# A change to a kernel

A Trainium2 kernel in raw Bass. Each change is traced through the code before it is run; then its result is given, and at the end why.

## The inputs

From the reference program:

~~~python
D_MODEL = 1024
BATCH = 1
SEQ = 256
DEPTH = 2
GRID_W = 64
CTX_LEN = 256
HEAD_DIM = 64
ROPE_THETA = 10000.0
Q_BLOCK = 128
MLA_HEADS = 8
MLA_Q_RANK = 256
MLA_KV_RANK = 128
MLA_NOPE = 64
MLA_ROPE = 32
MLA_V = 64
SWA_HEADS = 8
SWA_KV_HEADS = 2
SWA_GROUP = SWA_HEADS // SWA_KV_HEADS
WINDOW = 128
DIFF_HEADS = D_MODEL // (2 * HEAD_DIM)
D_FF = 2816
ALPHA = (2 * DEPTH) ** 0.25
BETA = (8 * DEPTH) ** -0.25
LN_EPS = 1e-5
RMS_EPS = 1e-6
NEG_INF = -1e30
N_EVEN = (DEPTH + 1) // 2
N_ODD = DEPTH // 2
EVEN_Q_SIZES = (MLA_Q_RANK, SWA_HEADS * HEAD_DIM)
EVEN_KV_SIZES = (MLA_KV_RANK, MLA_ROPE, SWA_KV_HEADS * HEAD_DIM, SWA_KV_HEADS * HEAD_DIM)
EVEN_Q_COLS = sum(EVEN_Q_SIZES)
EVEN_IN = EVEN_Q_COLS + sum(EVEN_KV_SIZES)
EVEN_OUT = MLA_HEADS * MLA_V + SWA_HEADS * HEAD_DIM
DIFF_QK_COLS = DIFF_HEADS * 2 * HEAD_DIM
ODD_IN = 3 * DIFF_QK_COLS
ODD_OUT = DIFF_HEADS * 2 * HEAD_DIM
DEPTH_2 = 1
D_MIX = 2 * D_MODEL
D_SSD = D_MIX // 2
D_SC = D_MIX - D_SSD
CHUNK = 128
def setup_inputs(seed=0):
    out = dict(first_inputs(seed))
    for name, value in second_inputs(seed + 1).items():
        if name != "x":
            out[name + "_2"] = value
    return out
def setup_inputs(seed=0):
    import zlib
    import numpy as np
    out = dict(_drawn_inputs(seed))
    spreads = {}
    factors = {'b_mod': 4.126,
     'ffn_conv_b': 6.977,
     'mla_q_norm': 8.0,
     'mla_w_qb': 3.184,
     'mla_kv_norm': 8.0,
     'swa_sink': 8.0,
     'diff_lam_q1': 3.116,
     'diff_lam_k2': 5.614,
     'diff_subln_g': 35.689,
     'sc_norm_2': 3.288,
     'norm_ffn_2': 2.896,
     'router_group_b_2': 33.216,
     'router_expert_b_2': 3.875,
     'norm_final_2': 22.785}
    for name, (base, spread) in spreads.items():
        noise = np.random.default_rng([zlib.crc32(name.encode()), seed]).standard_normal(out[name].shape)
        drawn = base * np.exp(spread * noise) if base else spread * noise
        out[name] = __import__('jax').numpy.asarray(drawn.astype(out[name].dtype))
    for name, factor in factors.items():
        out[name] = (out[name] * factor).astype(out[name].dtype)
    return out
~~~

## The kernel

This version passes the check below. Parts that the changes do not touch are left out, as marked.

~~~python
import math
from contextlib import ExitStack
import numpy as np
import concourse.bass as bass
from concourse import mybir
F32 = mybir.dt.float32
F32R = mybir.dt.float32r
ALU = mybir.AluOpType
ACT = mybir.ActivationFunctionType
AX = mybir.AxisListType
D = 1024
F = 2816
NF = F // 128
S = 256
NT = 272
TOFF = [0, 16, 144]
TLEN = [16, 128, 128]
NE = 16
ALPHA = 4.0 ** 0.25
LAM_INIT = 0.8 - 0.6 * math.exp(-0.3)
NEG = -1e30
SLOTS = 3
SLOT = 2048
SPLITS = 3
ARENA = 16800
HALF = NF // 2
CAP = 128
def vec_layout():
    at, n = {}, 0
    for name, cols in (
            ("bmod0", 48), ("bmod1", 48),
            ("ln1g0", 8), ("ln1b0", 8), ("ln2g0", 8), ("ln2b0", 8),
            ("ln1g1", 8), ("ln1b1", 8), ("ln2g1", 8), ("ln2b1", 8),
            ("cw0", 66), ("cw1", 66), ("cb0", 22), ("cb1", 22),
            ("qnorm", 2), ("kvnorm", 1), ("subln", 1),
            ("nmix", 8), ("scw", 64), ("scb", 16), ("dskip", 8), ("ssdn", 8),
            ("shw", 24), ("shn", 8), ("nffn", 8), ("nfin", 8),
            ("dtb", 16), ("alog", 16), ("rb", 20), ("sink", 8), ("lam", 256),
            ("cond", 16), ("rw", 160), ("wdt", 128)):
        at[name] = (n, cols)
        n += cols
    return at, n
def const_layout():
    at, n = {}, 0
    for name, cols in (
            ("ident", 128), ("o1024", 128), ("o256", 128), ("o128", 128), ("blk64", 128),
            ("ones", 128), ("tri", 128), ("sfx", 128), ("r128", 128), ("r96", 128),
            ("maska", 128), ("maskb", 128),
            ("cos128", 256), ("sin128", 256), ("cos96", 256), ("sin96", 256),
            ("rank", 4), ("eps5", 1), ("eps6", 1), ("sel4", 2), ("slot", 128)):
        at[name] = (n, cols)
        n += cols
    return at, n
def rope_table(dim):
    row = np.repeat(np.arange(S // 64), 64).astype(np.float32)
    col = np.tile(np.arange(64), S // 64).astype(np.float32)
# ... lines 57 to 63 left out
def rope_perm(dim):
    q = dim // 4
    r = np.zeros((dim, dim), np.float32)
    for i in range(q):
        for b in (0, 2 * q):
            r[b + q + i, b + i] = -1.0
            r[b + i, b + q + i] = 1.0
    return r
def consts():
    at, n = const_layout()
    c = np.zeros((128, n), np.float32)
    def put(name, v):
        o, k = at[name]
        c[:v.shape[0], o:o + v.shape[1]] = v
    i = np.arange(128)
    put("ident", np.eye(128, dtype=np.float32))
    put("o1024", np.full((128, 128), 1 / 1024, np.float32))
    put("o256", np.full((128, 128), 1 / 256, np.float32))
    put("o128", np.full((128, 128), 1 / 128, np.float32))
    put("blk64", (i[:, None] // 64 == i[None, :] // 64).astype(np.float32) / 64)
    put("ones", np.ones((128, 128), np.float32))
    put("tri", (i[:, None] <= i[None, :]).astype(np.float32))
    put("sfx", (i[:, None] > i[None, :]).astype(np.float32))
    r128 = np.zeros((128, 128), np.float32)
    r128[:64, :64] = r128[64:, 64:] = rope_perm(64)
    put("r128", r128)
    r96 = np.zeros((128, 128), np.float32)
    r96[64:96, 64:96] = rope_perm(32)
    put("r96", r96)
    put("maska", np.where(i[None, :] <= i[:, None], 0, NEG).astype(np.float32))
    put("maskb", np.where(i[None, :] >= i[:, None], 0, NEG).astype(np.float32))
    c64, s64 = rope_table(64)
    put("cos128", np.concatenate([c64, c64]))
    put("sin128", np.concatenate([s64, s64]))
    c32, s32 = rope_table(32)
    put("cos96", np.concatenate([np.ones((64, S), np.float32), c32]))
    put("sin96", np.concatenate([np.zeros((64, S), np.float32), s32]))
    put("rank", np.tile(np.array([[4, 3, 2, 1]], np.float32), (128, 1)))
    put("sel4", np.array([[1, 0], [0, 1], [1, 0], [0, 1]], np.float32))
    put("slot", np.tile(np.where(i < CAP, i + 1, 0).astype(np.float32), (128, 1)))
    put("eps5", np.full((128, 1), 1e-5, np.float32))
    put("eps6", np.full((128, 1), 1e-6, np.float32))
    return c
QPERM = [h + 4 * k for h in range(4) for k in range(2)]
RAW = ("qb", "kvb")
def chunk_plan():
    p = [(("mod", 0, i), 2048) for i in range(8)]
    p += [(("abin", 0), 2048), (("abin", 1), 2048), (("abin", 2), 2048), (("abin", 3), 8 * 160), (("abin", 4), 2048)]
    p += [(("kvb", 0), 768)]
    for half in range(2):
        p += [(("qb", half), 768)] + [(("kvb", 1), 256)] * half
        p += [(("mod", 0, i), 2048) for i in range(8 + 8 * half, 16 + 8 * half)]
    p += [(("about", i), 2048) for i in range(4)]
    p += ffn_plan(0)
    p += [(("din", (4 + i) % 12), 2048) for i in range(12)]
    p += [(("dout", i), 2048) for i in range(4)]
    p += ffn_plan(1)
    p += [(("win", i), 2048) for i in range(24)]
    p += [(("wout", half, i), 2048) for half in (1, 0) for i in range(4)]
    for e in range(NE + 1):
        if e < NE:
            p += [((kind, e, i), 2048) for kind in ("eg", "eu") for i in range(2)]
        if e:
            p += [(("ed", e - 1, i), 2048) for i in range(2)]
    return p
def ffn_plan(l):
    p = []
    for half in range(2):
# ... lines 132 to 139 left out
def pack_k(w):
    k, m = w.shape
    return w.reshape(k // 128, 128, m).transpose(1, 0, 2).reshape(128, -1)
def host_chunk(x, key):
    kind = key[0]
    if kind == "mod":
        i, half = divmod(key[2], 2)
# ... lines 147 to 166 left out
        l, half, j = key[1:]
# ... lines 168 to 173 left out
    if kind == "win":
        w = x["w_in_2"][0]
        bch = w[:, 3088:].reshape(D, 3, 8, 128).transpose(0, 2, 1, 3).reshape(D, 3072)
        i = key[1]
        return pack_k(w[:, 256 * i:256 * i + 256] if i < 12 else bch[:, 256 * (i - 12):256 * (i - 12) + 256])
    if kind == "wout":
        half, i = key[1:]
        return pack_k(x["w_out_2"][0][1024 * half:1024 * half + 1024, 256 * i:256 * i + 256])
    if kind in ("eg", "eu"):
        w = x["expert_w_gate_2" if kind == "eg" else "expert_w_up_2"][0, key[1]]
        return pack_k(w[512 * key[2]:512 * key[2] + 512])
    if kind == "ed":
        return pack_k(x["expert_w_down_2"][0, key[1]][256 * key[2]:256 * key[2] + 256])
def host_vec(x):
    at, n = vec_layout()
    v = np.zeros((128, n), np.float32)
    def cols(a):
        return np.asarray(a).reshape(-1, 128).T
    def put(name, a):
        o, k = at[name]
        v[:, o:o + k] = a
    for l in range(2):
        put(f"bmod{l}", cols(x["b_mod"][l]))
        for nm in ("ln1", "ln2"):
            put(f"{nm}g{l}", cols(x[f"{nm}_g"][l]))
            put(f"{nm}b{l}", cols(x[f"{nm}_b"][l]))
        put(f"cw{l}", cols(x["ffn_conv_w"][l]))
        put(f"cb{l}", cols(x["ffn_conv_b"][l]))
    put("qnorm", cols(x["mla_q_norm"][0]))
    put("kvnorm", cols(x["mla_kv_norm"][0]))
    put("subln", cols(x["diff_subln_g"][0]))
    put("nmix", cols(x["norm_mix_2"][0]))
    put("scw", cols(x["ssd_conv_w_2"][0]))
    put("scb", cols(x["ssd_conv_b_2"][0]))
    put("dskip", cols(np.repeat(x["D_skip_2"][0], 64)))
    put("ssdn", cols(x["ssd_norm_2"][0]))
    put("shw", cols(x["sc_conv_w_2"][0]))
    put("shn", cols(x["sc_norm_2"][0]))
    put("nffn", cols(x["norm_ffn_2"][0]))
    put("nfin", cols(x["norm_final_2"]))
    put("dtb", x["dt_bias_2"][0][None])
    put("alog", x["A_log_2"][0][None])
    put("rb", np.concatenate([x["router_group_b_2"][0], x["router_expert_b_2"][0]])[None])
    put("sink", x["swa_sink"][0][None])
    put("lam", np.concatenate([x["diff_lam_q1"][0], x["diff_lam_k1"][0],
                               x["diff_lam_q2"][0], x["diff_lam_k2"][0]])[None])
    put("cond", np.stack([cols(x["c"][0]), cols(x["c_ctx"])], -1).reshape(128, 16))
    put("rw", pack_k(np.concatenate([x["router_group_w_2"][0], x["router_expert_w_2"][0]], 1)))
    put("wdt", pack_k(x["w_in_2"][0][:, 3072:3088]))
    return v
class Queue:
    def __init__(self, sem):
        self.sem, self.n, self.items, self.seen = sem, 0, [], {}
    def wait(self, *toks):
        for t in toks:
            if t is not None and self.seen.get(t[0].name, 0) < t[1]:
                self.seen[t[0].name] = t[1]
                self.items.append((None, t))
    def do(self, fn, *toks, sig=True):
        self.wait(*toks)
        if sig:
            self.n += 1
        self.items.append((fn, sig))
        return (self.sem, self.n) if sig else None
    @property
    def last(self):
        return (self.sem, self.n) if self.n else None
    def emit(self, eng, first=0, end=None):
        for fn, a in self.items[first:end]:
            if fn is None:
                eng.wait_ge(a[0], a[1])
            else:
                ins = fn(eng)
                if a:
                    ins.then_inc(self.sem, 1)
def build(nc, wts, xin, meta, vecs, csts, out):
    vat, nv = vec_layout()
    cat, ncst = const_layout()
    plan = chunk_plan()
    with ExitStack() as ctx:
        sb = lambda name, shape: ctx.enter_context(nc.sbuf_tensor(name, shape, F32))
        sem = lambda name: ctx.enter_context(nc.semaphore(name))
        ring = sb("ring", [128, SLOTS * SLOT])
        X = sb("X", [128, 8, 512])
        XF = X.rearrange("p a b -> p (a b)")
        HH, HL = (ctx.enter_context(nc.sbuf_tensor(n, [128, 16 * NT], F32R)) for n in ("HH", "HL"))
        WH, WL = (ctx.enter_context(nc.sbuf_tensor(n, [128, SPLITS * SLOT], F32R)) for n in ("WH", "WL"))
        csr = ctx.enter_context(nc.sbuf_tensor("csr", [128, 8, 4], F32R))
        base = nc.sbuf_base
        arena = sb("arena", [128, ARENA])
        PARTS = nc.alloc_sbuf_tensor_at("parts", [128, 2 * HALF * 512], F32R, offset=base)
        vec = sb("vec", [128, nv])
        cst = sb("cst", [128, ncst])
        modv = [sb(f"modv{l}", [128, 48, 2]) for l in range(2)]
        scond = sb("scond", [128, 8, 2])
        mrow = sb("mrow", [4, 512])
        fold = sb("fold", [128, 8, 8])
        lnc = sb("lnc", [128, 4, 8])
        small = sb("small", [128, 256])
        MT = sb("MT", [128, 128])
        flag = ctx.enter_context(nc.sbuf_tensor("flag", [128, 1], mybir.dt.int32))
        ps = ctx.enter_context(nc.psum_tensor("ps", [128, 8, 512], F32))
        pe, act, dve, pool = (Queue(sem(n)) for n in ("s_pe", "s_act", "s_dve", "s_pool"))
        s_w = [sem(f"s_w{i}") for i in range(SLOTS)]
        s_v, s_c, s_x, s_m, s_out = (sem(n) for n in ("s_v", "s_c", "s_x", "s_m", "s_out"))
        VEC, CST, XIN, META = (s_v, 16), (s_c, 16), (s_x, 16), (s_m, 16)
        def V(name, i=0, n=1):
            return vec[:, vat[name][0] + i:vat[name][0] + i + n]
        def C(name, n=None):
            return cst[:, cat[name][0]:cat[name][0] + (n or cat[name][1])]
        ident = C("ident")
        EPS5, EPS6 = C("eps5"), C("eps6")
# ... lines 286 to 288 left out
        def take(keep=False):
            while bank_at[0] % 8 in kept:
                bank_at[0] += 1
            b = bank_at[0] % 8
            bank_at[0] += 1
            if keep:
                kept.add(b)
            pe.wait(bank_free[b])
            return b
        def free(b, tok):
            kept.discard(b)
            bank_free[b] = tok
# ... lines 301 to 306 left out
        def landed(n):
            return (s_w[n % SLOTS], 16 * (n // SLOTS + 1))
        def raw(n):
            a = (n % SLOTS) * SLOT
            return ring[:, a:a + plan[n][1]]
# ... lines 312 to 321 left out
        def chunk(*key):
            n = chunk_at[0]
            assert plan[n][0] == key, (plan[n], key)
            chunk_at[0] += 1
            for i in range(n, min(n + SPLITS, len(plan))):
                if i not in split_of and plan[i][0][0] not in RAW:
                    q = split_at[0] - SPLITS
                    if q < 0 or q in split_free:
                        split_chunk(i)
            if key[0] in RAW:
                pe.wait(landed(n))
                return raw(n)
            pe.wait(split_tok[n])
            return split_of[n][1:]
        def chunk_done():
            n = chunk_at[0] - 1
            if plan[n][0][0] in RAW:
                slot_free[n] = pe.last
            else:
                split_free[split_of[n][0]] = pe.last
        def mm(o, lhsT, rhs, start, stop, *toks, sig=False):
            return pe.do(lambda e: e.matmul(o, lhsT, rhs, start=start, stop=stop), *toks, sig=sig)
        def mm3(o, w, cols, x, k, nk, *toks, sig=False):
            mm(o, w[0][:, cols], x[0], k == 0, False, *toks)
            mm(o, w[0][:, cols], x[1], False, False)
            return mm(o, w[1][:, cols], x[0], False, k == nk - 1, sig=sig)
        def tr(o, i, idn, *toks, sig=False):
            return pe.do(lambda e: e.transpose(o, i, idn), *toks, sig=sig)
        def A(o, i, f, *toks, **kw):
            return act.do(lambda e: e.activation(o, i, f, **kw), *toks)
        def TT(o, a, b, op, *toks):
            return dve.do(lambda e: e.tensor_tensor(o, a, b, op), *toks)
        def TS(o, a, s1, s2, op0, op1, *toks):
            if s2 is None:
                return dve.do(lambda e: e.tensor_scalar(o, a, s1, None, op0), *toks)
            return dve.do(lambda e: e.tensor_scalar(o, a, s1, s2, op0, op1), *toks)
        def STT(o, a, s, b, op0, op1, *toks):
            return dve.do(lambda e: e.scalar_tensor_tensor(out=o, in0=a, scalar=s, in1=b, op0=op0, op1=op1), *toks)
        def CP(o, a, *toks):
            return dve.do(lambda e: e.tensor_copy(o, a), *toks)
        def RMAX(o, a, *toks):
            return dve.do(lambda e: e.tensor_reduce(o, a, AX.X, ALU.max), *toks)
        def RECIP(o, a, *toks):
            return dve.do(lambda e: e.reciprocal(o, a), *toks)
        def split(dst, src, *toks):
            t = A(dst[0], src, ACT.Copy, *toks)
            return TT(dst[1], src, dst[0].bitcast(F32), ALU.subtract, t, *toks)
        def parts(n, width):
            h = lambda t, a: t[:, a:a + n * width].rearrange("p (a b) -> p a b", a=n)
            return h(HH, 0), h(HL, 0)
        def at(p, k, *cols):
            return tuple(t[(slice(None), k) + (cols or (slice(None),))] for t in p)
        top = [0]
        def area(*shape):
            n = int(np.prod(shape))
            a = arena[:, top[0]:top[0] + n]
            top[0] += n
            assert top[0] <= ARENA, top[0]
            if len(shape) == 1:
                return a
            if len(shape) == 2:
                return a.rearrange("p (a b) -> p a b", a=shape[0])
            return a.rearrange("p (a b c) -> p a b c", a=shape[0], b=shape[1])
        def new_phase():
            top[0] = 0
            now = [pe.last, act.last, dve.last, pool.last]
            for q in (pe, act, dve, pool):
                q.wait(*now)
        pe.wait(VEC, CST)
        act.wait(VEC, CST)
        dve.wait(VEC, CST)
        t_cond = A(scond.rearrange("p a b -> p (a b)"), V("cond", 0, 16), ACT.Silu)
        t_cond = A(csr[:, :, 0:2], scond[:, :, :], ACT.Copy, t_cond)
        t_cond = TT(csr[:, :, 2:4], scond[:, :, :], csr[:, :, 0:2].bitcast(F32), ALU.subtract, t_cond)
        mod_tok = {}
        mod_bank = [None]
        row_free = [None]
        def mod_chunk(l, i):
            i, half = divmod(i, 2)
            w = chunk("mod", l, 2 * i + half)
            if half == 0:
                mod_bank[0] = take(keep=True)
            b = mod_bank[0]
            for k in range(4):
                for p in range(2):
                    t = mm(ps[0:4, b, :], csr[:, 4 * half + k, :], w[p][:, 512 * k:512 * k + 512],
                           half == k == p == 0, half == 1 and k == 3 and p == 1, t_cond, sig=(k == 3 and p == 1))
            chunk_done()
            if half == 0:
                return
            t = A(mrow[:, :], ps[0:4, b, :], ACT.Copy, t, row_free[0])
            free(b, t)
            b = take()
            for m in range(4):
                t = mm(ps[:, b, 2 * m:2 * m + 2], mrow[0:4, 128 * m:128 * m + 128], C("sel4")[0:4, :], True, True, t,
                       sig=(m == 3))
            row_free[0] = t
            bm = V(f"bmod{l}", 4 * i, 4).unsqueeze(2).to_broadcast([128, 4, 2])
            o = modv[l][:, 4 * i:4 * i + 4, :]
            t = TT(o, ps[:, b, 0:8].rearrange("p (m s) -> p m s", s=2), bm, ALU.add, t)
            free(b, t)
            if i in (2, 3, 8, 9):
                t = TS(o, o, 1.0, None, ALU.add, None, t)
            mod_tok[l, i // 2] = t
        def halves(n):
            return ((0, 0, 256), (1, 256, 512)) if n == 512 else ((0, 0, 256),)
        def fold_mod(l, sc, sh, gname, bname, lg):
            t = None
            for s in range(2):
                TT(fold[:, s, :], V(f"{gname}{lg}", 0, 8), modv[l][:, sc:sc + 8, s], ALU.mult, mod_tok[l, sc // 8])
                t = TT(fold[:, 4 + s, :], V(f"{bname}{lg}", 0, 8), modv[l][:, sc:sc + 8, s], ALU.mult)
                t = TT(fold[:, 2 + s, :], fold[:, 4 + s, :], modv[l][:, sh:sh + 8, s], ALU.add, t, mod_tok[l, sh // 8])
            TS(lnc[:, 0, :], V(f"{gname}{lg}", 0, 8), ALPHA, None, ALU.mult, None)
            return TS(lnc[:, 1, :], V(f"{bname}{lg}", 0, 8), ALPHA, None, ALU.mult, None)
        def layer_norm(y, ytok, bm, mtok, n, hout, xout, gtok, lat_only=False):
            SQ, T8, U8 = area(3, n), area(8, n), area(3, n)
            RS, SD = area(n), area(n)
            sqf, uf = [None] * 3, [None] * 3
            bv = take(keep=True)
            for j in range(8):
                c = TT(y[:, j, :], y[:, j, :], ps[:, bm, 0:n], ALU.subtract, mtok)
                q = A(SQ[:, j % 3, :], y[:, j, :], ACT.Square, c, sqf[j % 3])
                v = mm(ps[:, bv, 0:n], C("o1024"), SQ[:, j % 3, :], j == 0, j == 7, q, sig=True)
                sqf[j % 3] = v
            free(bm, c)
            s = A(SD, ps[:, bv, 0:n], ACT.Sqrt, v, bias=EPS5, scale=1.0)
            free(bv, s)
            r = RECIP(RS, SD, s)
            htok, xtok = [], []
            if hout is None:
                for j in range(8):
                    t = STT(T8[:, j, :], y[:, j, :], V("ln2g1", j), RS, ALU.mult, ALU.mult, r)
                    xtok.append(A(xout[:, j, 16:NT], T8[:, j, :], ACT.Identity, t, bias=V("ln2b1", j), scale=1.0))
                return None, xtok
            for j in range(8):
                for s, a, e in halves(n):
                    t = STT(T8[:, j, a:e], y[:, j, a:e], fold[:, s, j:j + 1], RS[:, a:e], ALU.mult, ALU.mult, r, gtok)
                for s, a, e in halves(n):
                    t = A(hout[0][:, j, a:e], T8[:, j, a:e], ACT.Identity, t, bias=fold[:, 2 + s, j:j + 1], scale=1.0)
                for s, a, e in halves(n):
                    h = STT(hout[1][:, j, a:e], T8[:, j, a:e], fold[:, 2 + s, j:j + 1],
                            hout[0][:, j, a:e].bitcast(F32), ALU.add, ALU.subtract, t)
                htok.append(h)
            nx = 256 if lat_only else n
            pool.wait(r, htok[7])
            for j in range(8):
                u = U8[:, j % 3, 0:nx]
                t = pool.do(lambda e, u=u, j=j: e.tensor_tensor(u, y[:, j, 0:nx], RS[:, 0:nx], ALU.mult), uf[j % 3])
                uf[j % 3] = A(y[:, j, 0:nx], u, ACT.Identity, t, gtok, scale=lnc[:, 0, j:j + 1], bias=lnc[:, 1, j:j + 1])
                xtok.append(uf[j % 3])
            return htok, xtok
        def out_proj(key, nk, src, stok, n, mt_per, l, gt, nxt, mean=True):
            ytok = []
            bm = take(keep=True) if mean else None
            def mean_of(j):
                return mm(ps[:, bm, 0:n], C("o1024"), X[:, j, 0:n], j == 0, j == 7, ytok[j], sig=(j == 7))
            for i in range(8 // mt_per):
                w = chunk(*key, i)
                c = nk and (w[0].shape[1] // nk)
                for m in range(mt_per):
                    j = i * mt_per + m
                    b = take()
                    for k in range(nk):
                        t = mm3(ps[:, b, 0:n], w, slice(c * k + 128 * m, c * k + 128 * m + 128), at(src, k, slice(0, n)),
                                k, nk, stok[k], sig=(k == nk - 1))
                    for s, a, e in halves(n):
                        y = STT(X[:, j, a:e], ps[:, b, a:e], modv[l][:, gt + j, s:s + 1], X[:, j, a:e],
                                ALU.mult, ALU.add, t, mod_tok[l, gt // 8], nxt[j])
                    free(b, y)
                    ytok.append(y)
                    if mean and j:
                        mean_of(j - 1)
                chunk_done()
            t = mean_of(7) if mean else None
            return ytok, bm, t
        def ffn(l, htok, xtok, n):
            new_phase()
            area(2 * HALF * 512)
            h2 = lambda a: PARTS[:, a * HALF * 512:a * HALF * 512 + HALF * n].rearrange("p (a b) -> p a b", a=HALF)
            H2 = (h2(0), h2(1))
            H = parts(8, n)
            T = area(3, n)
            SG = area(3, n)
            tfree = [None] * 3
            sfree = [None] * 3
            nh = n // 256
            for half in range(2):
                stok = []
                down = pe.last if half else None
                for i in range(HALF):
                    f = HALF * half + i
                    z = f % 3
                    w = chunk("gu", l, f)
                    bg, bu = take(), take()
                    for k in range(8):
                        tg = mm3(ps[:, bg, 0:n], w, slice(256 * k, 256 * k + 128), at(H, k), k, 8, htok[k], sig=(k == 7))
                    for k in range(8):
                        tu = mm3(ps[:, bu, 0:n], w, slice(256 * k + 128, 256 * k + 256), at(H, k), k, 8, sig=(k == 7))
                    chunk_done()
                    cw = lambda a: V(f"cw{l}", 22 * a + f, 1)
                    g3 = ps[:, bg, 0:n].rearrange("p (s t) -> p s t", s=nh)
                    t3 = T[:, z, :].rearrange("p (s t) -> p s t", s=nh)
                    t = A(T[:, z, :], ps[:, bg, 0:n], ACT.Identity, tg, tfree[z], scale=cw(1), bias=V(f"cb{l}", f))
                    t = STT(t3[:, :, 1:256], g3[:, :, 0:255], cw(0), t3[:, :, 1:256], ALU.mult, ALU.add, t)
                    t = STT(t3[:, :, 0:255], g3[:, :, 1:256], cw(2), t3[:, :, 0:255], ALU.mult, ALU.add, t)
                    free(bg, t)
                    t = A(SG[:, z, :], T[:, z, :], ACT.Silu, t, sfree[z])
                    tfree[z] = t
                    t = TT(SG[:, z, :], SG[:, z, :], ps[:, bu, 0:n], ALU.mult, t, tu)
                    free(bu, t)
                    t = split(at(H2, i), SG[:, z, :], t, down)
                    sfree[z] = t
                    stok.append(t)
                    if l == 0:
                        mod_chunk(1, f)
                if l == 0 and half:
                    mod_chunk(1, 22)
                    mod_chunk(1, 23)
                ytok, bm, mt = out_proj(("down", l, half), HALF, H2, stok, n, 1, l, 40, xtok, half == 1)
                xtok = ytok
            return ytok, bm, mt
        def steps(jobs, stages):
            depth = len(stages)
            state = [None] * len(jobs)
            for i in range(len(jobs) + depth - 1):
                for d, st in enumerate(stages):
                    j = i - d
                    if 0 <= j < len(jobs):
                        state[j] = st(j, jobs[j], state[j])
                yield i
        def run_jobs(jobs, stages):
            for _ in steps(jobs, stages):
                pass
        act.wait(XIN)
        dve.wait(XIN)
        for i in range(8):
            mod_chunk(0, i)
        HP = parts(8, 512)
        QS = area(4, 512)
        KS = area(512)
        KV = area(512)
        KR = area(512)
        QN = area(2, 512)
        QM = area(4, 512)
        KM = area(4, 512)
        VM = area(4, 512)
        VS = area(4, 128)
        TMP = area(2, 512)
        early = top[0]
        QA = area(2, 512)
        SQ = area(2, 512)
        RS = area(512)
        HT = area(3, 512)
        top[0] = early
        P = area(2, 2, 512)
        PT = area(2, 4, 256)
        htok, t_ax, ht_free = [], [], [None] * 3
# ... lines 579 to 586 left out
        def proj(w, c0, m, n=512):
            b = take()
            c = w[0].shape[1] // 8
            for k in range(8):
                t = mm3(ps[0:m, b, 0:n], w, slice(c * k + c0, c * k + c0 + m), at(HP, k, slice(0, n)), k, 8, htok[k],
                        sig=(k == 7))
            return b, t
        def keep_proj(dst, w, c0, m, n=512):
            b, t = proj(w, c0, m, n)
            t = A(dst, ps[0:m, b, 0:n], ACT.Copy, t)
            free(b, t)
            return t
# ... lines 599 to 612 left out
        def rms_low(src, toks, n, ones, gname, dst):
# ... lines 614 to 619 left out
            r = RECIP(RS[:, :], RS[:, :], s)
            act.wait(r)
            r = [STT(dst(m), src(m), V(gname, m), RS[:, :], ALU.mult, ALU.mult, r) for m in range(n)]
            act.wait(r[-1])
            return r
        w = chunk("abin", 0)
# ... lines 626 to 659 left out
        def mla_keys(w, i, h):
            b = take()
            t = mm(ps[0:64, b, :], w[:, 64 * i:64 * i + 64], KV[:, :], True, True, kv_tok[0], sig=True)
            km_tok[h % 4] = A(KM[0:64, h % 4, :], ps[0:64, b, :], ACT.Copy, t)
            free(b, km_tok[h % 4])
# ... lines 665 to 685 left out
        for m in range(4):
            qs_tok[m] = rope(QS[:, m, :], 128, "r128", "cos128", "sin128", qs_tok[m])
        act.wait(o_after)
        dve.wait(o_after)
        OP = HP
        mx, nm, sm, rv, es = (small[:, 16 * a:16 * a + 16] for a in range(5))
# ... lines 692 to 755 left out
        def att_pv(j, job, et):
# ... lines 757 to 772 left out
            if second:
                q0 = 0 if lat else 256
                hi, lo = at(OP, ot, slice(q0, q0 + 256))
                e = A(hi, ps[:, b, 0:256], ACT.Copy, t)
                e = TT(lo, ps[:, b, 0:256], hi.bitcast(F32), ALU.subtract, e)
                free(b, e)
                o_tok[ot] = e
            if j % 2 == 1 and mod_left:
                mod_chunk(0, mod_left.pop(0))
            return None
        stages = [att_scores, att_trans, att_pv]
        pairs = lambda h: [x for lat in (1, 0) for x in (("mla", h, lat), ("mla", h + 1, lat))]
        mod_left = list(range(8, 16))
        run_jobs(pairs(0) + pairs(2), stages)
        while mod_left:
            mod_chunk(0, mod_left.pop(0))
        w = chunk("qb", 1)
        act.wait(pe.last)
        dve.wait(pe.last)
        for h in range(4, 8):
            mla_queries(w, h - 4, h)
        chunk_done()
        w = chunk("kvb", 1)
        for h in range(4, 8):
            mla_keys(w, h - 4, h)
        chunk_done()
        mod_left = list(range(16, 24))
        run_jobs(pairs(4) + pairs(6) + [("swa", h, lat) for m in range(4) for lat in (1, 0) for h in (m, m + 4)], stages)
        while mod_left:
            mod_chunk(0, mod_left.pop(0))
        ytok, bm, mt = out_proj(("about",), 8, OP, o_tok, 512, 2, 0, 16, t_ax)
        t_f = fold_mod(0, 32, 24, "ln1g", "ln1b", 0)
        new_phase()
        htok, xtok = layer_norm(X, ytok, bm, mt, 512, parts(8, 512), None, t_f)
        ytok, bm, mt = ffn(0, htok, xtok, 512)
        t_f = fold_mod(1, 8, 0, "ln2g", "ln2b", 0)
        new_phase()
        htok, xtok = layer_norm(X, ytok, bm, mt, 512, parts(8, 512), None, t_f, lat_only=True)
        new_phase()
        Kd = area(8, 512)
        Vd = area(4, 1024)
        Qd = X[:, :, 256:512]
        TMP = area(2, 512)
        tmp_free = [None, None]
        P = area(2, 2, 512)
        PA = area(2, 2, 512)
        PT = area(2, 4, 256)
# ... lines 820 to 863 left out
        t_lam = TS(lm[:, 5:6], lm[:, 4:5], -LAM_INIT, None, ALU.add, None, tl)
        act.wait(o_after)
        dve.wait(o_after)
        OD = parts(8, 256)
        p_free = [None, None]
# ... lines 869 to 928 left out
        SQD = PA.rearrange("p a b c -> p (a b c)")
        RSD = P.rearrange("p a b c -> p (a b c)")
        act.wait(pe.last, dve.last)
        sq = [A(SQD[:, 256 * h:256 * h + 256], Qd[:, h, :], ACT.Square, od_tok[h]) for h in range(8)]
        rs = []
        for a in range(4):
            b = take()
            t = mm(ps[:, b, :], C("o128"), SQD[:, 512 * a:512 * a + 512], True, True, sq[2 * a + 1], sig=True)
            s = A(RSD[:, 512 * a:512 * a + 512], ps[:, b, :], ACT.Sqrt, t, bias=EPS6, scale=1.0)
            free(b, s)
            rs.append(s)
        for a in range(4):
            r = RECIP(RSD[:, 512 * a:512 * a + 512], RSD[:, 512 * a:512 * a + 512], rs[a])
            for h in (2 * a, 2 * a + 1):
                t = STT(Qd[:, h, :], Qd[:, h, :], sg, RSD[:, 256 * h:256 * h + 256], ALU.mult, ALU.mult, r, t_sg)
                od_tok[h] = split(at(OD, h), Qd[:, h, :], t)
        ytok, bm, mt = out_proj(("dout",), 8, OD, od_tok, 256, 2, 1, 16, xtok)
        t_f = fold_mod(1, 32, 24, "ln1g", "ln1b", 1)
        new_phase()
        XL = X[:, :, 0:256]
        R = XF[:, 0:8 * NT].rearrange("p (a b) -> p a b", a=8)
        htok, xtok = layer_norm(XL, ytok, bm, mt, 256, parts(8, 256), None, t_f)
        ytok, bm, mt = ffn(1, htok, xtok, 256)
        new_phase()
        _, xtok = layer_norm(XL, ytok, bm, mt, 256, None, R, None)
        act.wait(META)
        for j in range(8):
            t = A(R[:, j, 0:16], MT[:, 16 * j:16 * j + 16], ACT.Copy, xtok[-1])
        rtok = [t] * 8
        YP = parts(16, NT)
# ... lines 959 to 968 left out
        ZS = area(8, NT)
        XC = area(16, NT)
        YC = area(8, NT)
        XD = area(3, 1024)
        CBm = area(4, 656)
        EE = area(2, 656)
# ... lines 975 to 977 left out
        CV = spare[:, 0:816].rearrange("p (a b) -> p a b", a=3)
        CG = spare[:, 816:1360].rearrange("p (a b) -> p a b", a=2)
        SG2 = spare[:, 1360:1648].rearrange("p (a b) -> p a b", a=2)
        YS = XC[:, 8:16, :]
        UF = XD.rearrange("p a b -> p (a b)")[:, 0:8 * NT].rearrange("p (a b) -> p a b", a=8)
# ... lines 983 to 1007 left out
        def win_tile(w, m):
            b = take()
            for k in range(8):
                t = mm3(ps[:, b, 0:NT], w, slice(256 * k + 128 * m, 256 * k + 128 * m + 128), at(YP, k), k, 8, utok[k],
                        sig=(k == 7))
            return b, t
# ... lines 1014 to 1067 left out
        def dAc(c):
            return dA[0:TLEN[c], 16 * c:16 * c + 16]
# ... lines 1070 to 1172 left out
        sc_norm(7)
        act.wait(win_end)
        dve.wait(win_end)
        def wout_half(half, i, toks):
            w = chunk("wout", half, i)
            for m in range(2):
# ... lines 1179 to 1186 left out
        for _ in heads:
            pass
        SQ2, RS2 = XC, EE
        act.wait(pe.last, dve.last)
        sq = [A(SQ2[:, x, :], YS[:, x, :], ACT.Square, ys_tok[x]) for x in range(8)]
        wout_half(1, 0, yc_tok)
# ... lines 1193 to 1213 left out
        UT = tuple(PARTS[:, a:a + 3072].rearrange("p (c f) -> p c f", c=3) for a in (0, 3072))
        P = PARTS[:, 6144:7680].rearrange("p (c s) -> p c s", c=3)
        PT = PARTS[:, 7680:7680 + 4 * NT].rearrange("p (g t) -> p g t", g=4)
        Y = PARTS[:, 8768:9792], PARTS[:, 9792:10816]
        HT = tuple(PARTS[:, a:a + 1024].rearrange("p (z s) -> p z s", z=2) for a in (0, 1024))
        XG = parts(8, 512)
        UF = area(8, NT)
        RSTD = area(NT)
        SG = area(2, 512)
        CNT = area(16)
        CW = area(16)
# ... lines 1225 to 1238 left out
        def over(a, n=4):
            return a.unsqueeze(2).to_broadcast([128, 3, n])
        def first_max(src, m, h, tok):
            t = RMAX(m, src, tok)
            t = TT(h, src, over(m), ALU.is_equal, t)
            t = TT(h, h, C("rank").unsqueeze(1).to_broadcast([128, 3, 4]), ALU.mult, t)
            t = RMAX(col[:, 7, :], h, t)
            return TT(h, h, over(col[:, 7, :]), ALU.is_equal, t)
# ... lines 1247 to 1324 left out
        PF = P.bitcast(F32)
# ... lines 1326 to 1334 left out
        def slots_by_token(g):
            b = take()
            for c in range(3):
                o, n = TOFF[c], TLEN[c]
                t = tr(ps[:, b, o:o + n], PF[0:n, c, 128 * g:128 * g + 128], ident[0:n, 0:n], sig=(c == 2))
            t = A(PT[:, g, :], ps[:, b, 0:NT], ACT.Copy, t)
            free(b, t)
            pt_tok.append(t)
# ... lines 1343 to 1424 left out
        for q in spill:
            q.wait(*entry)
        G = arena[:, 0:4 * NT].rearrange("p (a b) -> p a b", a=4)
        CB = arena[:, 4 * NT:5 * NT]
        SB = arena[:, 5 * NT:5 * NT + 12]
# ... lines 1430 to 1441 left out
        def two_chunks(*key):
            over_loads.append((key, [pe.last] if over_loads else entry))
            pe.wait((s_over, 32 * len(over_loads)))
        def dense_in(kind, e, m):
            b = take()
            for k in range(8):
                t = mm(ps[:, b, 0:NT], ring[:, 512 * k + 128 * m:512 * k + 128 * m + 128], UF[:, k, :], k == 0, k == 7,
                       sig=(k == 7))
            return b, t
# ... lines 1451 to 1480 left out
        for q in spill:
            q.wait(*[o.last for o in spill])
        pe, act, dve = main
        cut = [len(q.items) for q in main]
# ... lines 1485 to 1487 left out
        RSTD = area(NT)
        OUT = area(8, NT)
# ... lines 1490 to 1493 left out
        def over_capacity(e, name):
            r = e.alloc_register("over_" + name)
            e.wait_ge(*flag_tok)
            e.reg_load(r, flag[0:1, 0:1])
            return e.If_ne(r, 0)
        def emit_all(e, i, name):
            main[i].emit(e, 0, cut[i])
            with over_capacity(e, name):
                spill[i].emit(e)
            main[i].emit(e, cut[i])
        @block.sync
        def _(sp):
            for n, (key, c) in enumerate(plan):
                if n >= SLOTS:
                    sp.wait_ge(*slot_free[n - SLOTS])
                s = n % SLOTS
                src = wts[int(offs[n]):int(offs[n + 1])].rearrange("(p c) -> p c", p=128)
                sp.dma_start(ring[:, s * SLOT:s * SLOT + c], src).then_inc(s_w[s], 16)
            with over_capacity(sp, "sp"):
                for n, (key, done) in enumerate(over_loads):
                    for t in done:
                        sp.wait_ge(*t)
                    for i in range(2):
                        m = index[key + (i,)]
                        src = wts[int(offs[m]):int(offs[m + 1])].rearrange("(p c) -> p c", p=128)
                        sp.dma_start(ring[:, i * SLOT:i * SLOT + SLOT], src).then_inc(s_over, 16)
                for q in spill:
                    sp.wait_ge(*q.last)
            for h in range(2):
                sp.wait_ge(*otok[4 * h + 3])
                sp.dma_start(out.rearrange("p (j t) -> p j t", j=8)[:, 4 * h:4 * h + 4, :],
                             OUT[:, 4 * h:4 * h + 4, 16:NT]).then_inc(s_out, 16)
            sp.wait_ge(s_out, 32)
        @block.gpsimd
        def _(e):
            e.dma_start(MT[:, :], meta).then_inc(s_m, 16)
            pool.emit(e)
        @block.scalar
        def _(e):
            e.dma_start(vec[:, :], vecs).then_inc(s_v, 16)
            e.dma_start(cst[:, :], csts).then_inc(s_c, 16)
            e.dma_start(X.rearrange("p a b -> p (a b)"), xin).then_inc(s_x, 16)
            emit_all(e, 1, "act")
        @block.vector
        def _(e):
            emit_all(e, 2, "dve")
        @block.tensor
        def _(e):
            emit_all(e, 0, "pe")
def kernel(**inputs):
    import concourse.bacc as bacc
    from concourse.bass_utils import run_bass_kernel_spmd as run
    x = {k: np.asarray(v) for k, v in inputs.items()}
    nc = bacc.Bacc("TRN2", target_bir_lowering=False, num_devices=1)
    fmajor = lambda a: a.T.reshape(8, 128, -1).transpose(1, 0, 2)
    xin = np.concatenate([fmajor(x["x"][0]), fmajor(x["ctx"][0])], -1).reshape(128, -1)
    arrays = {
        "wts": np.concatenate([host_chunk(x, k).reshape(-1) for k, _ in chunk_plan()]),
        "xin": xin,
        "meta": fmajor(x["meta_tokens_2"]).reshape(128, -1),
        "vecs": host_vec(x),
        "csts": consts(),
    }
    arrays = {k: np.ascontiguousarray(v) for k, v in arrays.items()}
    args = [nc.dram_tensor(k, v.shape, F32, kind="ExternalInput").ap() for k, v in arrays.items()]
    out = nc.dram_tensor("out", (128, 2048), F32, kind="ExternalOutput").ap()
    build(nc, *args, out)
    r = run(nc, [arrays], core_ids=[0])
    got = np.asarray(r.results[0]["out"]).reshape(128, 8, 256)
    return np.ascontiguousarray(got.transpose(2, 1, 0).reshape(1, 256, 1024))
~~~

## The check

Each version is built for the chip and then run in the instruction-level simulator with its race detector on. The run must end, and the outputs must be finite and agree with the reference within bounds. A version can fail by a data race, a semaphore race, a deadlock, NaN or inf, wrong values, a read of memory that it has not written, or a refusal by the build. The simulator fills memory that was never written with NaN and refuses most reads of bytes that still belong to an earlier tile.

## Change 1, to the kernel above

~~~diff
--- before.py
+++ after.py
@@ -36,7 +36,7 @@
             ("nmix", 8), ("scw", 64), ("scb", 16), ("dskip", 8), ("ssdn", 8),
             ("shw", 24), ("shn", 8), ("nffn", 8), ("nfin", 8),
             ("dtb", 16), ("alog", 16), ("rb", 20), ("sink", 8), ("lam", 256),
-            ("cond", 16), ("rw", 160), ("wdt", 128)):
+            ("rw", 160), ("wdt", 128)):
         at[name] = (n, cols)
         n += cols
     return at, n
@@ -184,11 +184,12 @@
         return pack_k(w[512 * key[2]:512 * key[2] + 512])
     if kind == "ed":
         return pack_k(x["expert_w_down_2"][0, key[1]][256 * key[2]:256 * key[2] + 256])
+def host_cols(a):
+    return np.asarray(a).reshape(-1, 128).T
 def host_vec(x):
     at, n = vec_layout()
     v = np.zeros((128, n), np.float32)
-    def cols(a):
-        return np.asarray(a).reshape(-1, 128).T
+    cols = host_cols
     def put(name, a):
         o, k = at[name]
         v[:, o:o + k] = a
@@ -217,7 +218,6 @@
     put("sink", x["swa_sink"][0][None])
     put("lam", np.concatenate([x["diff_lam_q1"][0], x["diff_lam_k1"][0],
                                x["diff_lam_q2"][0], x["diff_lam_k2"][0]])[None])
-    put("cond", np.stack([cols(x["c"][0]), cols(x["c_ctx"])], -1).reshape(128, 16))
     put("rw", pack_k(np.concatenate([x["router_group_w_2"][0], x["router_expert_w_2"][0]], 1)))
     put("wdt", pack_k(x["w_in_2"][0][:, 3072:3088]))
     return v
@@ -246,7 +246,7 @@
                 ins = fn(eng)
                 if a:
                     ins.then_inc(self.sem, 1)
-def build(nc, wts, xin, meta, vecs, csts, out):
+def build(nc, wts, xin, meta, vecs, conds, csts, out):
     vat, nv = vec_layout()
     cat, ncst = const_layout()
     plan = chunk_plan()
@@ -271,11 +271,12 @@
         lnc = sb("lnc", [128, 4, 8])
         small = sb("small", [128, 256])
         MT = sb("MT", [128, 128])
+        cond = sb("cond", [128, 16])
         flag = ctx.enter_context(nc.sbuf_tensor("flag", [128, 1], mybir.dt.int32))
         ps = ctx.enter_context(nc.psum_tensor("ps", [128, 8, 512], F32))
         pe, act, dve, pool = (Queue(sem(n)) for n in ("s_pe", "s_act", "s_dve", "s_pool"))
         s_w = [sem(f"s_w{i}") for i in range(SLOTS)]
-        s_v, s_c, s_x, s_m, s_out = (sem(n) for n in ("s_v", "s_c", "s_x", "s_m", "s_out"))
+        s_v, s_c, s_x, s_m, s_cd, s_out = (sem(n) for n in ("s_v", "s_c", "s_x", "s_m", "s_cd", "s_out"))
         VEC, CST, XIN, META = (s_v, 16), (s_c, 16), (s_x, 16), (s_m, 16)
         def V(name, i=0, n=1):
             return vec[:, vat[name][0] + i:vat[name][0] + i + n]
@@ -385,12 +386,9 @@
         def new_phase():
             top[0] = 0
             now = [pe.last, act.last, dve.last, pool.last]
-            for q in (pe, act, dve, pool):
+            for q in (act, dve, pool):
                 q.wait(*now)
-        pe.wait(VEC, CST)
-        act.wait(VEC, CST)
-        dve.wait(VEC, CST)
-        t_cond = A(scond.rearrange("p a b -> p (a b)"), V("cond", 0, 16), ACT.Silu)
+        t_cond = A(scond.rearrange("p a b -> p (a b)"), cond[:, :], ACT.Silu, (s_cd, 16))
         t_cond = A(csr[:, :, 0:2], scond[:, :, :], ACT.Copy, t_cond)
         t_cond = TT(csr[:, :, 2:4], scond[:, :, :], csr[:, :, 0:2].bitcast(F32), ALU.subtract, t_cond)
         mod_tok = {}
@@ -407,10 +405,18 @@
                     t = mm(ps[0:4, b, :], csr[:, 4 * half + k, :], w[p][:, 512 * k:512 * k + 512],
                            half == k == p == 0, half == 1 and k == 3 and p == 1, t_cond, sig=(k == 3 and p == 1))
             chunk_done()
-            if half == 0:
+            mod_finish()
+            if half:
+                t = A(mrow[:, :], ps[0:4, b, :], ACT.Copy, t, row_free[0])
+                free(b, t)
+                mod_left_over.append((l, i, t))
+        mod_left_over = []
+        def mod_finish():
+            if not mod_left_over:
                 return
-            t = A(mrow[:, :], ps[0:4, b, :], ACT.Copy, t, row_free[0])
-            free(b, t)
+            l, i, t = mod_left_over.pop()
+            for q in (pe, act, dve):
+                q.wait(VEC, CST)
             b = take()
             for m in range(4):
                 t = mm(ps[:, b, 2 * m:2 * m + 2], mrow[0:4, 128 * m:128 * m + 128], C("sel4")[0:4, :], True, True, t,
@@ -434,9 +440,9 @@
             TS(lnc[:, 0, :], V(f"{gname}{lg}", 0, 8), ALPHA, None, ALU.mult, None)
             return TS(lnc[:, 1, :], V(f"{bname}{lg}", 0, 8), ALPHA, None, ALU.mult, None)
         def layer_norm(y, ytok, bm, mtok, n, hout, xout, gtok, lat_only=False):
-            SQ, T8, U8 = area(3, n), area(8, n), area(3, n)
+            SQ, T8, HB = area(3, n), area(8, n), area(3, n)
             RS, SD = area(n), area(n)
-            sqf, uf = [None] * 3, [None] * 3
+            sqf = [None] * 3
             bv = take(keep=True)
             for j in range(8):
                 c = TT(y[:, j, :], y[:, j, :], ps[:, bm, 0:n], ALU.subtract, mtok)
@@ -453,22 +459,25 @@
                     t = STT(T8[:, j, :], y[:, j, :], V("ln2g1", j), RS, ALU.mult, ALU.mult, r)
                     xtok.append(A(xout[:, j, 16:NT], T8[:, j, :], ACT.Identity, t, bias=V("ln2b1", j), scale=1.0))
                 return None, xtok
+            hb_free = [None] * 3
+            htok = [None] * 8
+            nt = [None] * 8
+            for j in range(9):
+                if j < 8:
+                    nt[j] = TT(T8[:, j, :], y[:, j, :], RS, ALU.mult, r)
+                    for s, a, e in halves(n):
+                        t = A(HB[:, j % 3, a:e], T8[:, j, a:e], ACT.Identity, nt[j], gtok, hb_free[j % 3],
+                              scale=fold[:, s, j:j + 1], bias=fold[:, 2 + s, j:j + 1])
+                    hi = A(hout[0][:, j, :], HB[:, j % 3, :], ACT.Copy, t)
+                if j:
+                    i = j - 1
+                    htok[i] = TT(hout[1][:, i, :], HB[:, i % 3, :], hout[0][:, i, :].bitcast(F32), ALU.subtract, hi_tok)
+                    hb_free[i % 3] = htok[i]
+                hi_tok = hi
+            nx = 256 if lat_only else n
             for j in range(8):
-                for s, a, e in halves(n):
-                    t = STT(T8[:, j, a:e], y[:, j, a:e], fold[:, s, j:j + 1], RS[:, a:e], ALU.mult, ALU.mult, r, gtok)
-                for s, a, e in halves(n):
-                    t = A(hout[0][:, j, a:e], T8[:, j, a:e], ACT.Identity, t, bias=fold[:, 2 + s, j:j + 1], scale=1.0)
-                for s, a, e in halves(n):
-                    h = STT(hout[1][:, j, a:e], T8[:, j, a:e], fold[:, 2 + s, j:j + 1],
-                            hout[0][:, j, a:e].bitcast(F32), ALU.add, ALU.subtract, t)
-                htok.append(h)
-            nx = 256 if lat_only else n
-            pool.wait(r, htok[7])
-            for j in range(8):
-                u = U8[:, j % 3, 0:nx]
-                t = pool.do(lambda e, u=u, j=j: e.tensor_tensor(u, y[:, j, 0:nx], RS[:, 0:nx], ALU.mult), uf[j % 3])
-                uf[j % 3] = A(y[:, j, 0:nx], u, ACT.Identity, t, gtok, scale=lnc[:, 0, j:j + 1], bias=lnc[:, 1, j:j + 1])
-                xtok.append(uf[j % 3])
+                xtok.append(A(y[:, j, 0:nx], T8[:, j, 0:nx], ACT.Identity, gtok, scale=lnc[:, 0, j:j + 1],
+                              bias=lnc[:, 1, j:j + 1]))
             return htok, xtok
         def out_proj(key, nk, src, stok, n, mt_per, l, gt, nxt, mean=True):
             ytok = []
@@ -494,8 +503,16 @@
                 chunk_done()
             t = mean_of(7) if mean else None
             return ytok, bm, t
-        def ffn(l, htok, xtok, n):
-            new_phase()
+        def two_tiles(o0, o1, w, x, toks, by_k):
+            order = [(m, k) for k in range(8) for m in range(2)] if by_k else [(m, k) for m in range(2) for k in range(8)]
+            done = [None, None]
+            for m, k in order:
+                t = mm3((o0, o1)[m], w, slice(256 * k + 128 * m, 256 * k + 128 * m + 128), at(x, k), k, 8, toks[k], sig=(k == 7))
+                done[m] = t or done[m]
+            return done
+        def ffn(l, htok, xtok, n, fold_next=None):
+            top[0] = 0
+            t_f = None
             area(2 * HALF * 512)
             h2 = lambda a: PARTS[:, a * HALF * 512:a * HALF * 512 + HALF * n].rearrange("p (a b) -> p a b", a=HALF)
             H2 = (h2(0), h2(1))
@@ -507,16 +524,13 @@
             nh = n // 256
             for half in range(2):
                 stok = []
-                down = pe.last if half else None
+                down = pe.last if half else xtok[7]
                 for i in range(HALF):
                     f = HALF * half + i
                     z = f % 3
                     w = chunk("gu", l, f)
                     bg, bu = take(), take()
-                    for k in range(8):
-                        tg = mm3(ps[:, bg, 0:n], w, slice(256 * k, 256 * k + 128), at(H, k), k, 8, htok[k], sig=(k == 7))
-                    for k in range(8):
-                        tu = mm3(ps[:, bu, 0:n], w, slice(256 * k + 128, 256 * k + 256), at(H, k), k, 8, sig=(k == 7))
+                    tg, tu = two_tiles(ps[:, bg, 0:n], ps[:, bu, 0:n], w, H, htok, f == 0)
                     chunk_done()
                     cw = lambda a: V(f"cw{l}", 22 * a + f, 1)
                     g3 = ps[:, bg, 0:n].rearrange("p (s t) -> p s t", s=nh)
@@ -537,9 +551,13 @@
                 if l == 0 and half:
                     mod_chunk(1, 22)
                     mod_chunk(1, 23)
+                    mod_finish()
+                if half and fold_next:
+                    dve.wait(*htok)
+                    t_f = fold_mod(*fold_next)
                 ytok, bm, mt = out_proj(("down", l, half), HALF, H2, stok, n, 1, l, 40, xtok, half == 1)
                 xtok = ytok
-            return ytok, bm, mt
+            return ytok, bm, mt, t_f
         def steps(jobs, stages):
             depth = len(stages)
             state = [None] * len(jobs)
@@ -556,6 +574,7 @@
         dve.wait(XIN)
         for i in range(8):
             mod_chunk(0, i)
+        mod_finish()
         HP = parts(8, 512)
         QS = area(4, 512)
         KS = area(512)
@@ -786,6 +805,7 @@
         run_jobs(pairs(0) + pairs(2), stages)
         while mod_left:
             mod_chunk(0, mod_left.pop(0))
+        mod_finish()
         w = chunk("qb", 1)
         act.wait(pe.last)
         dve.wait(pe.last)
@@ -800,12 +820,12 @@
         run_jobs(pairs(4) + pairs(6) + [("swa", h, lat) for m in range(4) for lat in (1, 0) for h in (m, m + 4)], stages)
         while mod_left:
             mod_chunk(0, mod_left.pop(0))
+        mod_finish()
+        t_f = fold_mod(0, 32, 24, "ln1g", "ln1b", 0)
         ytok, bm, mt = out_proj(("about",), 8, OP, o_tok, 512, 2, 0, 16, t_ax)
-        t_f = fold_mod(0, 32, 24, "ln1g", "ln1b", 0)
         new_phase()
         htok, xtok = layer_norm(X, ytok, bm, mt, 512, parts(8, 512), None, t_f)
-        ytok, bm, mt = ffn(0, htok, xtok, 512)
-        t_f = fold_mod(1, 8, 0, "ln2g", "ln2b", 0)
+        ytok, bm, mt, t_f = ffn(0, htok, xtok, 512, (1, 8, 0, "ln2g", "ln2b", 0))
         new_phase()
         htok, xtok = layer_norm(X, ytok, bm, mt, 512, parts(8, 512), None, t_f, lat_only=True)
         new_phase()
@@ -942,13 +962,14 @@
             for h in (2 * a, 2 * a + 1):
                 t = STT(Qd[:, h, :], Qd[:, h, :], sg, RSD[:, 256 * h:256 * h + 256], ALU.mult, ALU.mult, r, t_sg)
                 od_tok[h] = split(at(OD, h), Qd[:, h, :], t)
+        dve.wait(*htok)
+        t_f = fold_mod(1, 32, 24, "ln1g", "ln1b", 1)
         ytok, bm, mt = out_proj(("dout",), 8, OD, od_tok, 256, 2, 1, 16, xtok)
-        t_f = fold_mod(1, 32, 24, "ln1g", "ln1b", 1)
         new_phase()
         XL = X[:, :, 0:256]
         R = XF[:, 0:8 * NT].rearrange("p (a b) -> p a b", a=8)
         htok, xtok = layer_norm(XL, ytok, bm, mt, 256, parts(8, 256), None, t_f)
-        ytok, bm, mt = ffn(1, htok, xtok, 256)
+        ytok, bm, mt, _ = ffn(1, htok, xtok, 256)
         new_phase()
         _, xtok = layer_norm(XL, ytok, bm, mt, 256, None, R, None)
         act.wait(META)
@@ -1509,6 +1530,11 @@
                 s = n % SLOTS
                 src = wts[int(offs[n]):int(offs[n + 1])].rearrange("(p c) -> p c", p=128)
                 sp.dma_start(ring[:, s * SLOT:s * SLOT + c], src).then_inc(s_w[s], 16)
+                if n == 1:
+                    sp.dma_start(vec[:, :], vecs).then_inc(s_v, 16)
+                    sp.dma_start(cst[:, :], csts).then_inc(s_c, 16)
+                if n == 5:
+                    sp.dma_start(X.rearrange("p a b -> p (a b)"), xin).then_inc(s_x, 16)
             with over_capacity(sp, "sp"):
                 for n, (key, done) in enumerate(over_loads):
                     for t in done:
@@ -1530,9 +1556,7 @@
             pool.emit(e)
         @block.scalar
         def _(e):
-            e.dma_start(vec[:, :], vecs).then_inc(s_v, 16)
-            e.dma_start(cst[:, :], csts).then_inc(s_c, 16)
-            e.dma_start(X.rearrange("p a b -> p (a b)"), xin).then_inc(s_x, 16)
+            e.dma_start(cond[:, :], conds).then_inc(s_cd, 16)
             emit_all(e, 1, "act")
         @block.vector
         def _(e):
@@ -1552,6 +1576,7 @@
         "xin": xin,
         "meta": fmajor(x["meta_tokens_2"]).reshape(128, -1),
         "vecs": host_vec(x),
+        "conds": np.stack([host_cols(x["c"][0]), host_cols(x["c_ctx"])], -1).reshape(128, 16),
         "csts": consts(),
     }
     arrays = {k: np.ascontiguousarray(v) for k, v in arrays.items()}
~~~

### Trace

1. The diff in order.
- `cond` leaves `vec`; `host_cols` is hoisted; `build` takes `conds`; SBUF tensor `cond` and semaphore `s_cd` are added.
- `new_phase` no longer makes PE wait. The opening VEC/CST waits go, and Silu reads `cond`.
- `mod_chunk` defers its second part to `mod_finish`, which carries the VEC/CST waits.
- `layer_norm` drops the Pool path; `U8` becomes `HB`; T8 now holds y·RS.
- `two_tiles` is added. `ffn` loses `new_phase`, uses `xtok[7]` as the first `down`, and calls `fold_mod` early.
- `fold_mod` moves ahead of `out_proj` in two other places.
- The vec, cst and X loads move to the sync queue.

2. Space. The words per partition are 48064 for ring, X, HH/HL, WH/WL, csr and arena, then vec 1112, cst 2696 and about 1201 others, 53073 in all or 212292 bytes. The usable limit is about 212,800. After the change vec is 1096 words and `cond` 16, so the sum is unchanged. Vec's new 4384 bytes are still a multiple of 32, so rounding adds nothing.

3. Who fills `cond` before Silu? `e.dma_start(cond[:, :], conds).then_inc(s_cd, 16)` stands first on scalar, and Silu carries `(s_cd, 16)`. The Trainium skill's DMA page says only the full 16 means the data landed, and 16 is awaited on a semaphore with one DMA. The host array is [128,16] with the old stacking. Argument order `wts, xin, meta, vecs, conds, csts` matches the dictionary order.

4. Is vec or cst read before its wait? `mod_chunk(0,0)` and `(0,1)` use csr, split weights and `mrow`, none of it from vec or cst. The first non-empty `mod_finish` comes in `(0,2)`; it queues VEC and CST on pe, act and dve before reading `sel4` or `bmod`. Everything later follows on those queues. split_chunk is partly left out and its lines are not guessed at.

5. Can the moved loads deadlock? vec and cst go out after ring load n=1, with no wait before them. X goes out after n=5, behind `slot_free[0..2]`. Those come from the splits queued by the first `chunk` call (n=0,1,2), where `q < 0`, ahead of any VEC or XIN wait on act and dve. `act.wait(XIN)` follows eight mod chunks; those need ring loads to n=9, whose slots are released by splits before that wait. No cycle appears.

6. Deferral of mod. First trips: (0,0) takes kept bank 0 and finds nothing to finish. (0,1) accumulates, copies to `mrow`, frees bank 0 and appends i=0. (0,2) takes bank 1 kept, multiplies, then `mod_finish` pops i=0, takes bank 2 and sets `row_free`. (0,3) copies to `mrow` waiting on that `row_free`. At most one entry is pending. Last trips: explicit `mod_finish()` calls follow chunks 7, 15, 23 and layer 1's 22/23. Thus `mod_tok[0,0..5]` and `mod_tok[1,0..5]` exist before `fold_mod` or `out_proj` index them: gt=16 needs key 2, sc=32 key 4, sh=24 key 3. The rotation gives each new bank its `bank_free` wait, and the kept one is skipped. Attention's own bank use is partly left out.

7. `layer_norm` at n=512. At j=0, DVE writes T8[0]; ACT waits `nt[0]`, writes both halves of HB[0], then hi. At j=1, `hi_tok` is still hi of 0, so `htok[0]` subtracts the right row. At j=3, slot 0 is rewritten; `hb_free[0]` is `htok[0]`, set at j=1. At j=8 only `htok[7]` is made, with hi of 7. No slot is overwritten early.

8. The xtok activations name only `gtok`. Could ACT read T8 unready, or overwrite y while DVE reads it? ACT already waited on `nt[7]` in the preceding loop, which covers every T8 write and every y read. Scale and bias from `lnc` are covered by `gtok`, the last DVE instruction of `fold_mod`. The arithmetic is y·RS·fold+shift and y·RS·lnc0+lnc1, as before up to rounding.

9. `ffn` without `new_phase`. Layer-norm areas at n=512: SQ 0–1536, T8 to 5632, HB to 7168, RS to 7680, SD to 8192. H2 hi spans 0–5632, lo 5632–11264, then T and SG to 14336. Does hi overwrite T8 early? `split` waits on `xtok[7]`, the last T8 reader. SQ's PE reads were awaited by the Sqrt through `v`. The lo write over HB comes after its ACT readers by `xtok[7]`, while RS and HB's DVE readers precede through `htok[7]`: PE waits for it, ACT waits for `tg`, and DVE waits for ACT. T and SG lie above 8192, so their last users predate the `new_phase` before `layer_norm`, which made act and dve wait on `pe.last`. At n=256 hi is 0–2816 over SQ and T8, and lo starts at 5632 past SD at 4096; that closes too.

10. PE without phase waits. PE writes only PSUM, guarded in the printed lines by `pe.wait(bank_free[b])`. Its reads name tokens: `htok[k]` for H, `stok[k]` for H2, `ytok[j]` for X, `q` for SQ. At each `new_phase`, writers reusing memory still wait on `pe.last`. Printed matmuls reading `KV`, `SQD` and `mrow` carry producer tokens. The rest, such as diff_pv and head_decay, is partly left out.

11. `two_tiles`. With f=0 the order is (0,0),(1,0),(0,1)... Two accumulation groups are open together, but bg and bu are different banks, and the Trainium skill's PSUM page confines the first matmul's clearing to its own bank. Each k waits `toks[k]`; at k=7 both tiles signal, so `tg` and `tu` are both real tokens.

12. The early `fold_mod` in `ffn` rewrites fold and lnc. Are ACT's old reads done? `htok` follows hi, which follows the fold reads. The lnc reads end at `xtok[7]`, which DVE awaited in the first split. The later move after the diff part sits behind a `new_phase` that made dve wait on `act.last`. The first call, before "about", precedes any printed use of fold.

13. Remaining order: with Pool's work gone, `pool.last` may be None, which `wait` skips. X's in-place mean subtraction waits `mtok`, so the PE mean is finished. `down` in half 1 is still `pe.last`.

14. No fault was found. The riskiest new access is H2's write over T8 and HB, closed by `down = pe.last if half else xtok[7]`. What remains is PE's lost phase wait in left-out lines. The forecast is a pass.

Verdict before the run: it passes the check (chance of passing: 85 in 100).

### Result

The version deadlocked.

~~~text
DeadlockException: Deadlock detected!
simulate(): machine quiescent with 40 timeline(s) still parked — deadlock:
  core 0 I-3273: parked on SemWait { wait: SyncWait { sync_type: semaphore, id: 109, ant_name: Some("s_x"), wait_mode: sem_ge_imm, wait_value: Some(16), wait_reg: None }, receive_overhead_ns: 11 }
  core 0 I-59: parked on SemWait { wait: SyncWait { sync_type: semaphore, id: 102, ant_name: Some("s_dve"), wait_mode: sem_ge_imm, wait_value: Some(2), wait_reg: None }, receive_overhead_ns: 0 }
  core 0 I-7499: parked on SemWait { wait: SyncWait { sync_type: semaphore, id: 102, ant_name: Some("s_dve"), wait_mode: sem_ge_imm, wait_value: Some(2), wait_reg: None }, receive_overhead_ns: 29 }
~~~

## Trying a fix

I-3273 awaits `s_x` at 16; I-59 and I-7499 await `s_dve` at 2. Engines are unnamed, and only three of 40 parked timelines are shown. `act.wait(XIN)` and `dve.wait(XIN)` stand before the first `mod_chunk`, not after eight as step 5 held. DVE signals 1 for csr; count 2 is likely chunk 0's split, queued behind XIN. PE awaits `split_tok[0]`, and sync, at n=3, `slot_free[0]`, likely the same count. X is issued only after n=5, so a cycle closes. The line that set it off is `if n == 5:`, which moved X off scalar. A repair must let the first splits run before XIN. Moving both waits below the mod loop keeps the late X load; VEC and CST go out at n=1, before any slot wait.

~~~diff
--- before.py
+++ after.py
@@ -571,9 +571,9 @@
             for _ in steps(jobs, stages):
                 pass
-        act.wait(XIN)
-        dve.wait(XIN)
         for i in range(8):
             mod_chunk(0, i)
         mod_finish()
+        act.wait(XIN)
+        dve.wait(XIN)
         HP = parts(8, 512)
         QS = area(4, 512)
~~~

Splits 0 to 2 no longer sit behind XIN, so loads 3 to 5 and then X can issue. The printed mod code reads no X, and both waits still precede the left-out code that likely makes the first X reads. No count or space changes. The remaining risk is a fault that the early deadlock hid, chiefly in left-out PE reads that relied on the phase wait; the printed tokens make a pass more likely. Chance of passing: 85 in 100.

The patched version passed the check.

The run confirms that the patched order ends and agrees with the reference; the patched version was not run on a chip. The patch cures the fault and adds no order. It keeps the X load after n=5 and gives up no part of the change. That a repair "must let the first splits run before XIN" was too strict: issuing X at n=1 beside vec and cst, before the first slot wait, would break the cycle as well (not run). That `s_dve` 2 is chunk 0's split, and that the first reads of X come after both waits, were guesses at left-out lines, marked likely.

## Why change 1 failed

The rule is the code's own: `Queue.wait` appends a wait where it is called, and `emit` issues items in that order, so a wait holds back everything queued after it. Before the change X was loaded from scalar ahead of `emit_all`, independent of the ring's slots. On a chip the failing order would hang too (not run): the Trainium skill's page on debugging hangs lists unsatisfiable semaphore waits as a cause.

The trace in hindsight. Step 5 went wrong. It asked the right question and got the slots right (X behind `slot_free[0..2]`, loads needed to n=9), but then stated that "`act.wait(XIN)` follows eight mod chunks" and that the splits are queued "ahead of any VEC or XIN wait". The VEC half holds, since those waits moved to `mod_finish`. The XIN half was assumed: the diff's own context line `dve.wait(XIN)` stands just above `for i in range(8):`.

Step 14 carries the error on by ranking the H2 overwrite as the main risk and finding no fault. The sums of step 2 recount correctly. Step 6's bank 0 rests on the starting value of `bank_at`, which is not printed; nothing here depends on it.

To carry over. When a load moves onto a queue that stalls for buffer slots, find where each consumer queue appends its wait for that load, and check that the work which frees the slots awaited ahead of the load does not stand behind that wait.
